# A change to a kernel

A Trainium2 kernel in raw Bass. Each change is traced through the code before it is run; then its result is given, and at the end why.

## The inputs

From the reference program:

~~~python
D_MODEL = 1024
BATCH = 1
SEQ = 256
DEPTH = 1
DEC_BATCH = 1
DEC_SEQ = 256
PAST_LEN = 128
A_HEADS = 8
A_KV_HEADS = 2
A_GROUP = A_HEADS // A_KV_HEADS
A_HEAD_DIM = 64
A_WIDTH = A_HEADS * A_HEAD_DIM
A_KV_WIDTH = A_KV_HEADS * A_HEAD_DIM
WINDOW = 128
BLOCK = 128
ROPE_DIM = A_HEAD_DIM // 4
ROPE_THETA = 500000.0
M_HEADS = 4
M_HEAD_DIM = 128
M_WIDTH = M_HEADS * M_HEAD_DIM
M_CHUNK = 128
CONV_W = 3
OFF_AQ = 0
OFF_AK = OFF_AQ + A_WIDTH
OFF_AV = OFF_AK + A_KV_WIDTH
OFF_MQ = OFF_AV + A_KV_WIDTH
OFF_MK = OFF_MQ + M_WIDTH
OFF_MV = OFF_MK + M_WIDTH
OFF_MO = OFF_MV + M_WIDTH
OFF_MG = OFF_MO + M_WIDTH
OFF_BG = OFF_MG + 4 * M_HEADS
IN_TOTAL = OFF_BG + 2 * D_MODEL
N_GROUPS = 4
EXPERTS_PER_GROUP = 4
N_EXPERTS = N_GROUPS * EXPERTS_PER_GROUP
TOP_K = 2
D_EXPERT = 512
EPS = 1e-6
NEG_BIG = -1e30
F32 = jnp.float32
kernel_name = "hybrid_bidir_swa_mlstm_hmoe_encoder"
_drawn_inputs = setup_inputs
def setup_inputs(seed: int = 0) -> dict:
    key = jax.random.key(seed)
    ks = jax.random.split(key, 32)
    D = D_MODEL
    def nrm(k, shape, scale):
        return jax.random.normal(k, shape, F32) * scale
    gate_b = jnp.concatenate([
        nrm(ks[9], (DEPTH, M_HEADS), 0.1),
        3.0 + 3.0 * jax.random.uniform(ks[10], (DEPTH, M_HEADS), F32),
        nrm(ks[11], (DEPTH, M_HEADS), 0.1),
        3.0 + 3.0 * jax.random.uniform(ks[12], (DEPTH, M_HEADS), F32),
    ], axis=-1)
    return {
        'x_prompt': nrm(ks[0], (BATCH, SEQ, D), 1.0),
        'x_sample': nrm(ks[1], (DEC_BATCH, DEC_SEQ, D), 1.0),
        'c_prompt': nrm(ks[2], (BATCH, D), 1.0),
        'c_sample': nrm(ks[3], (DEC_BATCH, D), 1.0),
        'ada_w': nrm(ks[4], (DEPTH, D, 6 * D), 0.5 * D ** -0.5),
        'ada_b': nrm(ks[5], (DEPTH, 6 * D), 0.02),
        'norm1_g': 1.0 + nrm(ks[6], (DEPTH, D), 0.02),
        'w_in': nrm(ks[7], (DEPTH, D, IN_TOTAL), D ** -0.5),
        'conv_w': nrm(ks[8], (DEPTH, CONV_W, 2 * M_WIDTH), CONV_W ** -0.5),
        'm_gate_b': gate_b,
        'attn_sink': nrm(ks[13], (DEPTH, A_HEADS), 0.5),
        'head_norm_g': 1.0 + nrm(ks[14], (DEPTH, M_WIDTH), 0.02),
        'w_up_attn': nrm(ks[15], (DEPTH, A_WIDTH, D), A_WIDTH ** -0.5),
        'w_up_mlstm': nrm(ks[16], (DEPTH, M_WIDTH, D), M_WIDTH ** -0.5),
        'w_out': nrm(ks[17], (DEPTH, D, D), D ** -0.5),
        'norm2_g': 1.0 + nrm(ks[18], (DEPTH, D), 0.02),
        'rg_w': nrm(ks[19], (DEPTH, D, N_GROUPS), D ** -0.5),
        'rg_b': nrm(ks[20], (DEPTH, N_GROUPS), 0.01),
        're_w': nrm(ks[21], (DEPTH, D, N_EXPERTS), D ** -0.5),
        're_b': nrm(ks[22], (DEPTH, N_EXPERTS), 0.01),
        'w_gate': nrm(ks[23], (DEPTH, N_EXPERTS, D, D_EXPERT), D ** -0.5),
        'w_up': nrm(ks[24], (DEPTH, N_EXPERTS, D, D_EXPERT), D ** -0.5),
        'w_down': nrm(ks[25], (DEPTH, N_EXPERTS, D_EXPERT, D), D_EXPERT ** -0.5),
        'final_norm_g': 1.0 + nrm(ks[26], (D,), 0.02),
    }
def setup_inputs(seed=0):
    import zlib
    import numpy as np
    out = dict(_drawn_inputs(seed))
    spreads = {}
    factors = {'ada_b': 3.159,
     'norm1_g': 7.478,
     'attn_sink': 8.0,
     'head_norm_g': 8.0,
     'norm2_g': 6.038,
     'rg_b': 53.536,
     're_b': 8.0,
     'final_norm_g': 7.662}
    for name, (base, spread) in spreads.items():
        noise = np.random.default_rng([zlib.crc32(name.encode()), seed]).standard_normal(out[name].shape)
        drawn = base * np.exp(spread * noise) if base else spread * noise
        out[name] = __import__('jax').numpy.asarray(drawn.astype(out[name].dtype))
    for name, factor in factors.items():
        out[name] = (out[name] * factor).astype(out[name].dtype)
    return out
~~~

## The kernel

This version passes the check below. Parts that the changes do not touch are left out, as marked.

~~~python
from contextlib import ExitStack
import numpy as np
import concourse.bass as bass
from concourse import mybir
F32 = mybir.dt.float32
I32 = mybir.dt.int32
U32 = mybir.dt.uint32
ALU = mybir.AluOpType
ACT = mybir.ActivationFunctionType
AX = mybir.AxisListType
P = 128
D = 1024
KD = D // P
REQS, SEQ = 2, 256
TOK = REQS * SEQ
TT = TOK // P
TPR = SEQ // P
COLS = 512
A_HEADS, A_KV, A_HD = 8, 2, 64
PAIRS = A_HEADS // A_KV
ROPE_DIM, ROPE_THETA = 16, 500000.0
M_HEADS, M_HD = 4, 128
KM = M_HEADS
VW = M_HD + 1
OFF_AQ, OFF_AK, OFF_MQ, OFF_MK = 0, 512, 768, 1280
OFF_MV, OFF_MO, OFF_MG, OFF_BG = 1792, 2304, 2816, 2832
N_GRP, PER_GRP = 4, 4
N_EXP = N_GRP * PER_GRP
D_EXP = 512
KF = D_EXP // P
MOE_TILES = (2 * TOK + N_EXP * (P - 1)) // P
EPS = 1e-6
BIG = 1e30
FRONT_SLOTS = 3
SCRATCH = 4096
EARLY = {"ident": (0, 128), "maskL": (128, 256), "maskU": (384, 256), "cos": (640, 256),
         "sin": (896, 256), "perm": (1152, 128)}
EARLY_W = 1280
LATE = {"tri": (0, 128), "ones": (128, 128), "iota": (256, 128), "iota4": (384, 4), "tokid": (388, 4)}
LATE_W = 392
BLOCKS = (["ada0", "ada1", "ada2", "ada3", "kvg", "aq", "mq", "mk", "mv", "mo"]
# ... lines 42 to 70 left out
def ada_groups(b, empties):
    return ([(f"ada{b}", "v"), (f"ada{b + 1}", "v")]
            + [(f"spread{b + n}.{r}", empties) for n in range(2) for r in range(REQS)])
GROUPS = list_groups()
INDEX = {name: n for n, (name, _) in enumerate(GROUPS)}
BANKS = 8
def emptied_count(name):
    n = INDEX[name]
    return sum(1 for _, e in GROUPS[:n + 1] if e == GROUPS[n][1])
LAST_USE = {"kvg": "av", "aq": "raw4", "mq": "conv3", "mk": "conv7", "mv": "mv3", "mo": "mo3",
# ... lines 81 to 83 left out
def hybrid_layer(nc, x_prompt, x_sample, c_prompt, c_sample, ada_w, ada_b, norm1_g, w_in, conv_w,
# ... lines 85 to 88 left out
    with ctx:
        def sb(name, shape, dt=F32):
            return ctx.enter_context(nc.sbuf_tensor(name, shape, dt))
        def sem(name):
            return ctx.enter_context(nc.semaphore(name))
# ... lines 94 to 104 left out
        og = sb("og", [P, TT, COLS])
# ... lines 106 to 116 left out
        small = sb("small", [P, 64])
# ... lines 118 to 125 left out
        eps = sb("eps", [P, 1])
        psum = ctx.enter_context(nc.psum_tensor("psum", [P, BANKS, COLS], F32))
        h2_rows = nc.dram_tensor("h2_rows", [TOK, D], F32, kind="Internal").ap()
        y_rows = nc.dram_tensor("y_rows", [MOE_TILES * P, D], F32, kind="Internal").ap()
        ebuf = g1b[:, :, :].rearrange("p r d -> p (r d)")[:, 0:1536].rearrange(
            "p (b d n) -> p b d n", b=2, d=2)
        crow = hm[0:REQS, 0:2, :].rearrange("p a b -> p (a b)")
        biasrow = slot3[0:REQS, 3328:3840]
        gains = slot3[0:32, 3840:3968]
        def const(name):
            a, w = EARLY[name]
            return early[:, a:a + w]
# ... lines 138 to 157 left out
        lc = {n: late[:, a:a + w] for n, (a, w) in LATE.items()}
        route = mvf[:, D + LATE_W:D + LATE_W + 640]
        h2 = pTflat.rearrange("p (b d) -> p b d", b=2)
        hmf = hm[:, :, :].rearrange("p a b -> p (a b)")
        h2T = hmf.rearrange("p (b k t) -> p b k t", b=2, k=KD)
        hTf = hT[:, :, :].rearrange("p a b -> p (a b)")
        xs = hTf[:, 0:2048].rearrange("p (b d) -> p b d", b=2)
        ybuf = hTf[:, 2048:4096].rearrange("p (b d) -> p b d", b=2)
# ... lines 166 to 171 left out
        junk = g1b[:, 1, :]
        sqjunk = hTf[:, 0:1024]
        pair = [mqkf[:, n * D:(n + 1) * D] for n in range(4)]
        ids = sb("ids", [P, 24], U32)
        pos = sb("pos", [P, TT, 2], U32)
        topw = sb("topw", [P, TT, 2])
        tile_expert = sb("tile_expert", [1, 24], I32)
        hot_place = [pTflat[:, n * P:(n + 1) * P] for n in range(2 * TT)]
        hot_tile = [route[:, 256 + n * 24:280 + n * 24] for n in range(2 * TT)]
        moe_slot = [slot3[:, :], slots45[:, 0, :], front_ring[:, 1, :], slots45[:, 1, :],
                    front_ring[:, 2, :], front_ring[:, 0, :]]
        landed = [sem(f"landed{i}") for i in range(FRONT_SLOTS)]
# ... lines 184 to 218 left out
        onehots_ready = sem("onehots_ready")
        hot_slots_ready = sem("hot_slots_ready")
        tiles_ready = sem("tiles_ready")
        xs_landed = [sem(f"xs_landed{i}") for i in range(2)]
        xT_full = sem("xT_full")
        xT_act = sem("xT_act")
        xT_dve = sem("xT_dve")
        gate_full = sem("gate_full")
        up_full = sem("up_full")
        silu_done = sem("silu_done")
        he_ready = sem("he_ready")
        heT_full = sem("heT_full")
        heT_emptied = sem("heT_emptied")
        down_full = sem("down_full")
        y_act = sem("y_act")
        y_dve = sem("y_dve")
        y_stored = [sem(f"y_stored{i}") for i in range(2)]
# ... lines 236 to 245 left out
        def block_of(name):
            n = BLOCKS.index(name)
            return front_ring[:, n % FRONT_SLOTS, :]
        def wait_block(eng, name):
            n = BLOCKS.index(name)
            eng.wait_ge(landed[n % FRONT_SLOTS], block_landed[n])
        def bank(name, width=COLS):
            return psum[:, INDEX[name] % BANKS, 0:width]
        def wait_full(eng, name):
            eng.wait_ge(psum_full, INDEX[name] + 1)
        def wait_emptied(eng, name):
            eng.wait_ge(dve_emptied if GROUPS[INDEX[name]][1] == "v" else act_emptied,
                        emptied_count(name))
        def wait_bank(eng, name):
            if INDEX[name] >= BANKS:
                wait_emptied(eng, GROUPS[INDEX[name] - BANKS][0])
        def row_bcast(ap, n=P):
            return ap.rearrange("(a n) -> a n", a=1).to_broadcast([n, ap.shape[0]])
        block = ctx.enter_context(nc.Block())
        @block.sync
        def _(sp):
            for r in range(REQS):
# ... lines 268 to 278 left out
            for n, name in enumerate(BLOCKS):
# ... lines 280 to 298 left out
                if name == "kvg":
                    sp.dma_start(dst[:, :, 256:272],
                                 w_in[0, :, OFF_MG:OFF_MG + 16].rearrange("(k p) n -> p k n", p=P)
                                 ).then_inc(done, 16)
            def expert(s):
                return sp.value_load(tile_expert[0:1, bass.ds(s, 1)], min_val=0, max_val=N_EXP - 1)
            def load_in(e, q, which):
                w = (w_gate, w_up)[which]
                sp.dma_start(moe_slot[3 * q + which],
                             w[0, bass.ds(e, 1)].rearrange("e (p k) n -> (e p) (k n)", k=KD)
                             ).then_inc(moe_landed[3 * q + which], 16)
            def load_down(e, q):
                sp.dma_start(moe_slot[3 * q + 2],
                             w_down[0, bass.ds(e, 1)].rearrange("e (p k) n -> (e p) (k n)", k=KF)
                             ).then_inc(moe_landed[3 * q + 2], 16)
            sp.wait_ge(tiles_ready, 1)
            before = expert(0)
            load_in(before, 0, 0)
            wait_full(sp, "wo3.1")
            load_in(before, 0, 1)
            e = expert(1)
            load_in(e, 1, 0)
            wait_full(sp, "ada11")
            load_in(e, 1, 1)
            load_down(before, 1)
            def tile_loads(s, q, first=False):
                e, before = expert(s), expert(s - 1)
                sp.wait_ge(gate_full, s - 1)
                load_in(e, q, 0)
                sp.wait_ge(up_full, s - 1)
                load_in(e, q, 1)
                if not first:
                    sp.wait_ge(down_full, s - 2)
                load_down(before, q)
            tile_loads(2, 0, first=True)
            with sp.Fori(3, MOE_TILES, 2) as s:
                tile_loads(s, 1)
                tile_loads(s + 1, 0)
            last = MOE_TILES - 1
            e = expert(last)
            sp.wait_ge(down_full, last - 1)
            load_down(e, (last + 1) % 2)
        @block.tensor
        def _(pe):
            def chunks(name):
                return block_of(name).rearrange("p (k n) -> p k n", k=KD)
            def product(name, out, lhs, rhs, count, finish=True):
                for k in range(count):
                    mm = pe.matmul(out, lhs(k), rhs(k), start=(k == 0), stop=(k == count - 1))
                if finish:
                    mm.then_inc(psum_full, 1)
            def columns_out(name, block_name, col):
                wait_bank(pe, name)
                w = chunks(block_name)
                product(name, bank(name), lambda k: w[:, k, col:col + P], lambda k: hT[:, k, :], KD)
            def tokens_out(name, block_name, t, cols=COLS):
                wait_bank(pe, name)
                w = chunks(block_name)
                product(name, bank(name, cols), lambda k: hT[:, k, t * P:(t + 1) * P],
                        lambda k: w[:, k, 0:cols], KD)
            def transposes(name, srcs, idn=None):
                wait_bank(pe, name)
                out = bank(name).rearrange("p (n t) -> p n t", t=P)
                for n, s in enumerate(srcs):
                    mm = pe.transpose(out[:, n, :], s, ident)
                mm.then_inc(psum_full, 1)
            def ada(b):
                name = f"ada{b}"
                wait_block(pe, name)
                wait_bank(pe, name)
                w = chunks(name)
                product(name, bank(name)[0:REQS, :], lambda k: cT[:, k, :], lambda k: w[:, k, :], KD)
            def mod_turn(b):
                name = f"modT{b}"
                wait_bank(pe, name)
                wait_emptied(pe, f"ada{b}")
                for c in range(4):
                    mm = pe.transpose(bank(name)[:, c * REQS:(c + 1) * REQS],
                                      modrow[:, b % 2, c * P:(c + 1) * P], ident[0:REQS, 0:REQS])
                mm.then_inc(psum_full, 1)
            def ada_pair(b):
                ada(b)
                ada(b + 1)
                for n in range(2):
                    wait_emptied(pe, f"ada{b + n}")
                    for r in range(REQS):
                        name = f"spread{b + n}.{r}"
                        wait_bank(pe, name)
                        pe.matmul(bank(name), ident[0:REQS, r:r + 1].to_broadcast([REQS, P]),
                                  modrow[:, (b + n) % 2, :], start=True, stop=True).then_inc(psum_full, 1)
# ... lines 389 to 419 left out
            def swap(n):
                wait_bank(pe, f"swap{n}")
                wait_emptied(pe, f"raw{n}")
                pe.matmul(bank(f"swap{n}"), perm, raw[n % 2], start=True, stop=True).then_inc(psum_full, 1)
# ... lines 424 to 453 left out
            def branch_gate(c):
                if c % 4 == 0:
                    wait_block(pe, f"bg{c // 4}")
                columns_out(f"bg{c}", f"bg{c // 4}", (c % 4) * P)
# ... lines 458 to 507 left out
            def turn_probs(b):
                pe.wait_ge(probs_ready, b + 1)
                for n in range(4):
                    transposes(f"pT{b}.{n}", [probs[:, b % 2, 2 * n + i // 2, (i % 2) * P:(i % 2 + 1) * P]
                                              for i in range(4)])
# ... lines 513 to 600 left out
            def weights(q, part, k):
                return moe_slot[3 * q + part].rearrange("p (k n) -> p k n", k=k)
            def turn_x(s, q, nth):
                pe.wait_ge(xs_landed[q], 16 * nth)
                v = xs[:, q, :].rearrange("t (p k) -> t k p", k=KD)
                for k in range(KD):
                    mm = pe.transpose(psum[:, 3 + k // 4, (k % 4) * P:(k % 4 + 1) * P], v[:, k, :], ident)
                mm.then_inc(xT_full, 1)
            def expand(s, q, nth, part):
                w = weights(q, part, KD)
                out, done = (bank_gate, gate_full) if part == 0 else (bank_up, up_full)
                pe.wait_ge(moe_landed[3 * q + part], 16 * nth)
                for k in range(KD):
                    mm = pe.matmul(out, xsT[:, k, :], w[:, k, :], start=(k == 0), stop=(k == KD - 1))
                mm.then_inc(done, 1)
            def turn_he(q):
                v = he[:, q, :].rearrange("t (p k) -> t k p", k=KF)
                for k in range(KF):
                    mm = pe.transpose(bank_heT[:, k * P:(k + 1) * P], v[:, k, :], ident)
                mm.then_inc(heT_full, 1)
            def contract(q, nth):
                w = weights(q, 2, KF)
                pe.wait_ge(moe_landed[3 * q + 2], 16 * nth)
                for h in range(2):
                    for k in range(KF):
                        mm = pe.matmul(psum[:, 5 + h, :], heT[:, k, :], w[:, k, h * COLS:(h + 1) * COLS],
                                       start=(k == 0), stop=(k == KF - 1))
                mm.then_inc(down_full, 1)
# ... lines 629 to 633 left out
            def tile_step(s, q, fills, fills_down, first=False):
                turn_x(s, q, fills)
                pe.wait_ge(he_ready, s)
                turn_he(1 - q)
                pe.wait_ge(xT_act, s + 1)
                pe.wait_ge(xT_dve, s + 1)
                pe.wait_ge(silu_done, s)
                expand(s, q, fills, 0)
                expand(s, q, fills, 1)
                pe.wait_ge(heT_emptied, s)
                if not first:
                    pe.wait_ge(y_act, s - 1)
                    pe.wait_ge(y_dve, s - 1)
                contract(q, fills_down)
            tile_step(1, 1, 1, 1, first=True)
            tile_step(2, 0, 2, 1)
            with pe.Fori(1, (MOE_TILES - 1) // 2) as i:
                tile_step(i * 2 + 1, 1, i + 1, i + 1)
                tile_step(i * 2 + 2, 0, i + 2, i + 1)
            last = MOE_TILES - 1
            pe.wait_ge(he_ready, last + 1)
            turn_he(last % 2)
            pe.wait_ge(heT_emptied, last + 1)
            pe.wait_ge(y_act, last)
            pe.wait_ge(y_dve, last)
            contract((last + 1) % 2, (last + 1) // 2 + (last + 1) % 2)
        @block.scalar
        def _(act):
            steps = [0]
            def link(ins):
                steps[0] += 1
                ins.then_inc(act_chain, 1)
                act.wait_ge(act_chain, steps[0])
# ... lines 667 to 696 left out
            def copy_raw(n):
                wait_full(act, f"raw{n}")
                if n >= 2:
                    wait_emptied(act, f"swap{n - 2}")
                act.activation(raw[n % 2], bank(f"raw{n}"), ACT.Copy).then_inc(act_emptied, 1)
# ... lines 702 to 712 left out
            for t in range(TT):
                wait_full(act, f"mv{t}")
                act.activation(mvb[:, t, :, 0:M_HD], bank(f"mv{t}").rearrange("p (h e) -> p h e", h=M_HEADS),
                               ACT.Copy).then_inc(act_emptied, 1)
            wait_full(act, "gateT")
            act.activation(gateT[:, 0], bank("gateT", 32).rearrange("p (d t h) -> p d t h", d=2, t=TT), ACT.Copy)
            act.activation(gateT[:, 1], bank("gateT", 64)[:, 32:64].rearrange("p (d t h) -> p d t h", d=2, t=TT),
                           ACT.Exp).then_inc(act_emptied, 1)
            for t in range(TT):
                wait_full(act, f"mo{t}")
                act.activation(og[:, t, :], bank(f"mo{t}"), ACT.Tanh, scale=0.5).then_inc(act_emptied, 1)
            def branch_gate(c):
                wait_full(act, f"bg{c}")
                act.activation(bgate[:, c, :], bank(f"bg{c}"), ACT.Tanh, scale=0.5).then_inc(act_emptied, 1)
            def softmax_exp(b):
                act.wait_ge(negmax_ready, b + 1)
                st = stat[:, b % 2]
                for h in range(A_HEADS):
                    act.activation(probs[:, b % 2, h, :], probs[:, b % 2, h, :], ACT.Exp,
                                   bias=st[:, 1, h:h + 1], accum_out=st[:, 3, h:h + 1])
                act.activation(st[:, 4, :], st[:, 2, :], ACT.Exp).then_inc(probs_ready, 1)
            def decay_exp(u):
                wait_emptied(act, f"mrow{u}")
                act.activation(ebuf[:, u % 2], ebuf[:, u % 2], ACT.Exp).then_inc(decay_ready, 1)
# ... lines 737 to 753 left out
            def spread(b, dst, scale):
                for n in range(2):
                    for r in range(REQS):
                        name = f"spread{b + n}.{r}"
                        wait_full(act, name)
                        act.activation(dst[:, r, n * COLS:(n + 1) * COLS], bank(name), ACT.Copy,
                                       scale=scale).then_inc(act_emptied, 1)
# ... lines 761 to 786 left out
            act.activation(route[:, 80:100], route[:, 80:100], ACT.Exp).then_inc(gate_exp, 1)
            def empty_x():
                act.activation(xsT[:, 0:4, :], psum[:, 3, :].rearrange("p (k t) -> p k t", k=4), ACT.Copy
                               ).then_inc(xT_act, 1)
            def silu(q):
                act.activation(sg[:, q, :], psum[:, 0, :], ACT.Silu).then_inc(silu_done, 1)
            def empty_he():
                act.activation(heT, psum[:, 2, :].rearrange("p (k t) -> p k t", k=KF), ACT.Copy
                               ).then_inc(heT_emptied, 1)
            def empty_y(q):
                act.activation(ybuf[:, q, 0:COLS], psum[:, 5, :], ACT.Copy).then_inc(y_act, 1)
            def store_y(s, q):
                act.dma_start(y_rows[bass.ds(s * P, P), :], ybuf[:, q, :]).then_inc(y_stored[q], 16)
            act.wait_ge(xT_full, 1)
            empty_x()
            act.wait_ge(gate_full, 1)
            silu(0)
            act.wait_ge(xT_full, 2)
            empty_x()
            act.wait_ge(heT_full, 1)
            empty_he()
            act.wait_ge(gate_full, 2)
            silu(1)
            act.wait_ge(down_full, 1)
            empty_y(0)
            act.wait_ge(y_act, 1)
            act.wait_ge(y_dve, 1)
            store_y(0, 0)
            act.wait_ge(xT_full, 3)
            empty_x()
            act.wait_ge(heT_full, 2)
            empty_he()
            act.wait_ge(gate_full, 3)
            act.wait_ge(he_ready, 1)
            silu(0)
            act.wait_ge(down_full, 2)
            empty_y(1)
            act.wait_ge(y_act, 2)
            act.wait_ge(y_dve, 2)
            store_y(1, 1)
            with act.Fori(1, (MOE_TILES - 1) // 2) as i:
                for n in range(2):
                    q = (1 + n) % 2
                    s = i * 2 + (1 + n)
                    act.wait_ge(xT_full, s + 1)
                    empty_x()
                    act.wait_ge(heT_full, s)
                    empty_he()
                    act.wait_ge(gate_full, s + 1)
                    act.wait_ge(he_ready, s - 1)
                    silu(q)
                    act.wait_ge(down_full, s)
                    act.wait_ge(y_stored[1 - q], i * 16)
                    empty_y(1 - q)
                    act.wait_ge(y_act, s)
                    act.wait_ge(y_dve, s)
                    store_y(i * 2 + n, 1 - q)
            last = MOE_TILES - 1
            act.wait_ge(heT_full, last + 1)
            empty_he()
            act.wait_ge(down_full, last + 1)
            act.wait_ge(y_stored[last % 2], 16 * (last // 2))
            empty_y(last % 2)
            act.wait_ge(y_act, last + 1)
            act.wait_ge(y_dve, last + 1)
            store_y(last, last % 2)
            for t in range(TT):
                act.wait_ge(x2_ready, t + 1)
                link(act.activation(junk, xbuf[:, t, :], ACT.Square, accum_out=small[:, 48 + t:49 + t]))
                act.activation(small[:, 52 + t:53 + t], small[:, 48 + t:49 + t], ACT.Sqrt, scale=1.0 / D,
                               bias=eps[:, 0:1]).then_inc(x2_root, 1)
            for t in range(TT):
                act.wait_ge(y_ready, t + 1)
# ... lines 860 to 863 left out
        def _(dve):
            steps = [0]
            def link(ins):
                steps[0] += 1
                ins.then_inc(dve_chain, 1)
                dve.wait_ge(dve_chain, steps[0])
            def emptied(ins):
                ins.then_inc(dve_emptied, 1)
# ... lines 872 to 879 left out
            def ada_bias(b):
                name = f"ada{b}"
                wait_full(dve, name)
                dve.wait_ge(bias_landed, 16 * (b + 1))
                if b < 4 and b >= 2:
                    wait_full(dve, f"modT{b - 2}")
                elif b >= 4:
                    prev = f"modT{b - 2}" if b < 6 else f"spread{b - 2}.1"
                    wait_full(dve, prev)
                emptied(dve.tensor_tensor(modrow[:, b % 2, :], bank(name)[0:REQS, :], biasrow, ALU.add))
            def mod_turned(b):
                wait_full(dve, f"modT{b}")
                emptied(dve.tensor_copy(modT[:, b], bank(f"modT{b}")[:, 0:8].rearrange("p (c r) -> p c r", c=4)))
# ... lines 893 to 941 left out
            def scans(dst, src, first, first_op, second_op):
                for d in range(2):
                    for r in range(REQS):
                        o, i = dst[:, d, r * SEQ:(r + 1) * SEQ], src[:, d, r * SEQ:(r + 1) * SEQ]
                        a = i if first is None else first
                        if d == 1:
                            o, i, a = o[:, ::-1], i[:, ::-1], a[:, ::-1]
                        link(dve.tensor_tensor_scan(o, a, i, 0.0, first_op, second_op))
# ... lines 950 to 955 left out
            def rotate(n):
                wait_emptied(dve, f"raw{n}")
                two = lambda ap: ap.rearrange("p (r t) -> p r t", r=REQS)
                table = lambda c: const(c).rearrange("p (a t) -> p a t", a=1).to_broadcast([P, REQS, SEQ])
                link(dve.tensor_tensor(two(rot[:, n, :]), two(raw[n % 2]), table("cos"), ALU.mult))
                wait_full(dve, f"swap{n}")
                link(dve.tensor_tensor(two(tmp[:, :]), two(bank(f"swap{n}")), table("sin"), ALU.mult))
                emptied(dve.tensor_tensor(rot[:, n, :], rot[:, n, :], tmp[:, :], ALU.add))
                wait_emptied(dve, f"swap{n}")
            def conv(c):
                wait_full(dve, f"conv{c}")
                if c >= 2:
                    dve.wait_ge(conv_done, c - 1)
                a = acc[c % 2].rearrange("p (r t) -> p r t", r=REQS)
                u = bank(f"conv{c}").rearrange("p (r t) -> p r t", r=REQS)
                w = [gainT[:, 8 + 8 * j + c:9 + 8 * j + c] for j in range(3)]
                link(dve.tensor_scalar(a, u, w[1], None, ALU.mult))
                link(dve.scalar_tensor_tensor(out=a[:, :, 1:SEQ], in0=u[:, :, 0:SEQ - 1], scalar=w[0],
                                              in1=a[:, :, 1:SEQ], op0=ALU.mult, op1=ALU.add))
                emptied(dve.scalar_tensor_tensor(out=a[:, :, 0:SEQ - 1], in0=u[:, :, 1:SEQ], scalar=w[2],
                                                 in1=a[:, :, 0:SEQ - 1], op0=ALU.mult, op1=ALU.add))
# ... lines 977 to 1000 left out
            def decays(u):
# ... lines 1002 to 1009 left out
                L, U = const("maskL"), const("maskU")
# ... lines 1011 to 1150 left out
            def three(a, w, n=4):
                return route[:, a:a + w].rearrange("p (t n) -> p t n", n=n)
            def over(ap, n=4):
                return ap.rearrange("p (t a) -> p t a", a=1).to_broadcast([P, TT, n])
# ... lines 1155 to 1162 left out
            def first_hot(out, vals, top):
                link(dve.tensor_tensor(out, vals, over(top), ALU.is_equal))
                link(dve.tensor_tensor(out, out, iota4, ALU.mult))
                link(dve.tensor_reduce(lo, out, AX.X, ALU.min))
                link(dve.tensor_tensor(out, iota4, over(lo), ALU.is_equal))
# ... lines 1168 to 1240 left out
            for t in range(TT):
                for n in range(2):
                    link(dve.tensor_scalar(hot_place[2 * t + n], lc["iota"], place_of[:, t, n:n + 1], None, ALU.is_equal))
                    dve.tensor_scalar(hot_tile[2 * t + n], lc["iota"][:, 0:24], tile_of[:, t, n:n + 1],
                                      lc["tokid"][:, t:t + 1], ALU.is_equal, ALU.mult
                                      ).then_inc(hot_slots_ready, 1)
            te = hmf[0:1, 512:512 + 24 * N_EXP].rearrange("p (s e) -> p s e", e=N_EXP)
            tf = hmf[0:1, 1024:1048]
            link(dve.tensor_tensor(te, ends[0:1, :].rearrange("p (a e) -> p a e", a=1).to_broadcast([1, 24, N_EXP]),
                                   lc["iota"][0:1, 0:24].rearrange("p (s a) -> p s a", a=1)
                                   .to_broadcast([1, 24, N_EXP]), ALU.is_le))
            link(dve.tensor_reduce(tf, te, AX.X, ALU.add))
            dve.tensor_scalar(tile_expert[:, :], tf, float(N_EXP - 1), None, ALU.min).then_inc(tiles_ready, 1)
            wait_full(dve, "ids")
            emptied(dve.tensor_copy(ids[:, :], bank("ids", 24)))
            def empty_x():
                dve.tensor_copy(xsT[:, 4:8, :], psum[:, 4, :].rearrange("p (k t) -> p k t", k=4)
                                ).then_inc(xT_dve, 1)
            def gated(q):
                dve.tensor_tensor(he[:, q, :], sg[:, q, :], psum[:, 1, :], ALU.mult).then_inc(he_ready, 1)
            def empty_y(q):
                dve.tensor_copy(ybuf[:, q, COLS:D], psum[:, 6, :]).then_inc(y_dve, 1)
            dve.wait_ge(xT_full, 1)
            empty_x()
            dve.wait_ge(silu_done, 1)
            dve.wait_ge(up_full, 1)
            gated(0)
            for s in (1, 2):
                dve.wait_ge(xT_full, s + 1)
                empty_x()
                dve.wait_ge(silu_done, s + 1)
                dve.wait_ge(up_full, s + 1)
                dve.wait_ge(heT_full, s - 1) if s >= 2 else None
                gated(s % 2)
                dve.wait_ge(down_full, s)
                empty_y((s - 1) % 2)
            with dve.Fori(1, (MOE_TILES - 1) // 2) as i:
                for n in range(2):
                    q = (1 + n) % 2
                    s = i * 2 + (1 + n)
                    dve.wait_ge(xT_full, s + 1)
                    empty_x()
                    dve.wait_ge(silu_done, s + 1)
                    dve.wait_ge(up_full, s + 1)
                    dve.wait_ge(heT_full, s - 1)
                    gated(q)
                    dve.wait_ge(down_full, s)
                    dve.wait_ge(y_stored[1 - q], i * 16)
                    empty_y(1 - q)
            last = MOE_TILES - 1
            dve.wait_ge(down_full, last + 1)
            dve.wait_ge(y_stored[last % 2], 16 * (last // 2))
            empty_y(last % 2)
            for t in range(TT):
                a, b = pair[(2 * t) % 4], pair[(2 * t + 1) % 4]
                for n in range(2):
# ... lines 1297 to 1306 left out
                                         in1=fgain, op0=ALU.mult, op1=ALU.mult).then_inc(y_ready, 1)
        @block.gpsimd
        def _(pool):
            with nc.allow_non_contiguous_dma(reason="router weights"):
                pool.dma_start(router_w[:, :, 0:4], rg_w[0].rearrange("(k p) n -> p k n", p=P)).then_inc(router_landed, 16)
                pool.dma_start(router_w[:, :, 4:20], re_w[0].rearrange("(k p) n -> p k n", p=P)).then_inc(router_landed, 16)
            for b in range(12):
                if b >= 1:
                    wait_emptied(pool, f"ada{b - 1}")
                pool.dma_start(biasrow, ada_b[:, b * COLS:(b + 1) * COLS].to_broadcast([REQS, COLS])
                               ).then_inc(bias_landed, 16)
                if b == 5:
                    wait_full(pool, "oT3")
                    for r in range(REQS):
                        pool.dma_start(xbuf[:, 2 * r:2 * r + 2, :],
                                       x_in[r][0].rearrange("(t p) d -> p t d", p=P)).then_inc(x_again, 16)
                    wait_full(pool, "num7.1")
                    pool.dma_start(gain2, row_bcast(norm2_g[0])).then_inc(late_landed, 16)
                    pool.dma_start(late, late_consts).then_inc(late_landed, 16)
                if b == 9:
                    for t in range(TT):
                        pool.wait_ge(h2_ready, t + 1)
                        pool.dma_start(h2_rows[t * P:(t + 1) * P, :], h2[:, t % 2, :]).then_inc(h2_stored[t % 2], 16)
            wait_emptied(pool, "wo3.1")
            pool.dma_start(fgain, row_bcast(final_norm_g)).then_inc(fgain_landed, 16)
            for b in range(2):
                pool.wait_ge(h2_stored[b], 16 * (TT // 2))
            wait_emptied(pool, "ids")
            for s in range(MOE_TILES):
                if s >= 2:
                    pool.wait_ge(xT_full, s - 1)
                pool.indirect_dma_start(xs[:, s % 2, :], None, h2_rows,
                                        bass.IndirectOffsetOnAxis(ap=ids[:, s:s + 1], axis=0)
                                        ).then_inc(xs_landed[s % 2], 16)
            pool.wait_ge(y_stored[0], 16 * ((MOE_TILES + 1) // 2))
            pool.wait_ge(y_stored[1], 16 * (MOE_TILES // 2))
            for t in range(TT):
                for n in range(2):
                    if t >= 2:
                        pool.wait_ge(x2_ready, t - 1)
                    pool.indirect_dma_start(pair[(2 * t + n) % 4], None, y_rows,
                                            bass.IndirectOffsetOnAxis(ap=pos[:, t, n:n + 1], axis=0)
                                            ).then_inc(pair_landed[(2 * t + n) % 4], 16)
# ... lines 1350 to 1354 left out
    def put(table, where, name, value):
        a, w = table[name]
        where[:, a:a + w] = value
# ... lines 1358 to 1382 left out
INPUTS = ["x_prompt", "x_sample", "c_prompt", "c_sample", "ada_w", "ada_b", "norm1_g", "w_in", "conv_w",
          "m_gate_b", "attn_sink", "head_norm_g", "w_up_attn", "w_up_mlstm", "w_out", "norm2_g", "rg_w",
          "rg_b", "re_w", "re_b", "w_gate", "w_up", "w_down", "final_norm_g"]
def kernel(**inputs):
# ... lines 1387 to 1391 left out
    args = [nc.dram_tensor(n, a.shape, mybir.dt.from_np(a.dtype), kind="ExternalInput").ap()
            for n, a in arrays.items()]
    for name in ("y_prompt", "y_sample"):
        args.append(nc.dram_tensor(name, (1, SEQ, D), F32, kind="ExternalOutput").ap())
# ... lines 1396 to 1399 left out
~~~

## The check

Each version is built for the chip and then run in the instruction-level simulator with its race detector on. The run must end, and the outputs must be finite and agree with the reference within bounds. A version can fail by a data race, a semaphore race, a deadlock, NaN or inf, wrong values, a read of memory that it has not written, or a refusal by the build. The simulator fills memory that was never written with NaN and refuses most reads of bytes that still belong to an earlier tile.

## Change 1, to the kernel above

~~~diff
--- before.py
+++ after.py
@@ -28,7 +28,9 @@
 N_EXP = N_GRP * PER_GRP
 D_EXP = 512
 KF = D_EXP // P
-MOE_TILES = (2 * TOK + N_EXP * (P - 1)) // P
+MAX_TILES = (2 * TOK + N_EXP * (P - 1)) // P
+MAX_PAIRS = (MAX_TILES + 1) // 2
+MIN_PAIRS = 2 * TOK // P // 2
 EPS = 1e-6
 BIG = 1e30
 FRONT_SLOTS = 3
@@ -126,7 +128,7 @@
         eps = sb("eps", [P, 1])
         psum = ctx.enter_context(nc.psum_tensor("psum", [P, BANKS, COLS], F32))
         h2_rows = nc.dram_tensor("h2_rows", [TOK, D], F32, kind="Internal").ap()
-        y_rows = nc.dram_tensor("y_rows", [MOE_TILES * P, D], F32, kind="Internal").ap()
+        y_rows = nc.dram_tensor("y_rows", [2 * MAX_PAIRS * P, D], F32, kind="Internal").ap()
         ebuf = g1b[:, :, :].rearrange("p r d -> p (r d)")[:, 0:1536].rearrange(
             "p (b d n) -> p b d n", b=2, d=2)
         crow = hm[0:REQS, 0:2, :].rearrange("p a b -> p (a b)")
@@ -172,11 +174,12 @@
         junk = g1b[:, 1, :]
         sqjunk = hTf[:, 0:1024]
         pair = [mqkf[:, n * D:(n + 1) * D] for n in range(4)]
-        ids = sb("ids", [P, 24], U32)
+        ids = sb("ids", [P, 2 * MAX_PAIRS], U32)
         pos = sb("pos", [P, TT, 2], U32)
         topw = sb("topw", [P, TT, 2])
-        tile_expert = sb("tile_expert", [1, 24], I32)
+        tile_expert = sb("tile_expert", [1, 2 * MAX_PAIRS + 1], I32)
         hot_place = [pTflat[:, n * P:(n + 1) * P] for n in range(2 * TT)]
+        ids_now = sb("ids_now", [P, 2], U32)
         hot_tile = [route[:, 256 + n * 24:280 + n * 24] for n in range(2 * TT)]
         moe_slot = [slot3[:, :], slots45[:, 0, :], front_ring[:, 1, :], slots45[:, 1, :],
                     front_ring[:, 2, :], front_ring[:, 0, :]]
@@ -219,6 +222,9 @@
         onehots_ready = sem("onehots_ready")
         hot_slots_ready = sem("hot_slots_ready")
         tiles_ready = sem("tiles_ready")
+        zeros_ready = sem("zeros_ready")
+        zeros_stored = sem("zeros_stored")
+        rows_stored = sem("rows_stored")
         xs_landed = [sem(f"xs_landed{i}") for i in range(2)]
         xT_full = sem("xT_full")
         xT_act = sem("xT_act")
@@ -261,6 +267,10 @@
                 wait_emptied(eng, GROUPS[INDEX[name] - BANKS][0])
         def row_bcast(ap, n=P):
             return ap.rearrange("(a n) -> a n", a=1).to_broadcast([n, ap.shape[0]])
+        def load_last_pair(eng):
+            eng.wait_ge(tiles_ready, 1)
+            return eng.value_load(tile_expert[0:1, 2 * MAX_PAIRS:2 * MAX_PAIRS + 1],
+                                  min_val=MIN_PAIRS - 1, max_val=MAX_PAIRS - 1)
         block = ctx.enter_context(nc.Block())
         @block.sync
         def _(sp):
@@ -311,7 +321,7 @@
                 sp.dma_start(moe_slot[3 * q + 2],
                              w_down[0, bass.ds(e, 1)].rearrange("e (p k) n -> (e p) (k n)", k=KF)
                              ).then_inc(moe_landed[3 * q + 2], 16)
-            sp.wait_ge(tiles_ready, 1)
+            last_pair = load_last_pair(sp)
             before = expert(0)
             load_in(before, 0, 0)
             wait_full(sp, "wo3.1")
@@ -321,23 +331,20 @@
             wait_full(sp, "ada11")
             load_in(e, 1, 1)
             load_down(before, 1)
-            def tile_loads(s, q, first=False):
+            def tile_loads(s, q):
                 e, before = expert(s), expert(s - 1)
                 sp.wait_ge(gate_full, s - 1)
                 load_in(e, q, 0)
                 sp.wait_ge(up_full, s - 1)
                 load_in(e, q, 1)
-                if not first:
-                    sp.wait_ge(down_full, s - 2)
+                sp.wait_ge(xT_full, s)
                 load_down(before, q)
-            tile_loads(2, 0, first=True)
-            with sp.Fori(3, MOE_TILES, 2) as s:
-                tile_loads(s, 1)
-                tile_loads(s + 1, 0)
-            last = MOE_TILES - 1
-            e = expert(last)
-            sp.wait_ge(down_full, last - 1)
-            load_down(e, (last + 1) % 2)
+            with sp.Fori(1, last_pair + 1) as i:
+                tile_loads(i * 2, 0)
+                tile_loads(i * 2 + 1, 1)
+            e = expert(last_pair * 2 + 1)
+            sp.wait_ge(down_full, last_pair * 2)
+            load_down(e, 0)
         @block.tensor
         def _(pe):
             def chunks(name):
@@ -646,17 +653,16 @@
                     pe.wait_ge(y_dve, s - 1)
                 contract(q, fills_down)
             tile_step(1, 1, 1, 1, first=True)
-            tile_step(2, 0, 2, 1)
-            with pe.Fori(1, (MOE_TILES - 1) // 2) as i:
+            last_pair = load_last_pair(pe)
+            with pe.Fori(1, last_pair + 1) as i:
+                tile_step(i * 2, 0, i + 1, i)
                 tile_step(i * 2 + 1, 1, i + 1, i + 1)
-                tile_step(i * 2 + 2, 0, i + 2, i + 1)
-            last = MOE_TILES - 1
-            pe.wait_ge(he_ready, last + 1)
-            turn_he(last % 2)
-            pe.wait_ge(heT_emptied, last + 1)
-            pe.wait_ge(y_act, last)
-            pe.wait_ge(y_dve, last)
-            contract((last + 1) % 2, (last + 1) // 2 + (last + 1) % 2)
+            pe.wait_ge(he_ready, last_pair * 2 + 2)
+            turn_he(1)
+            pe.wait_ge(heT_emptied, last_pair * 2 + 2)
+            pe.wait_ge(y_act, last_pair * 2 + 1)
+            pe.wait_ge(y_dve, last_pair * 2 + 1)
+            contract(0, last_pair + 1)
         @block.scalar
         def _(act):
             steps = [0]
@@ -718,6 +724,7 @@
             act.activation(gateT[:, 0], bank("gateT", 32).rearrange("p (d t h) -> p d t h", d=2, t=TT), ACT.Copy)
             act.activation(gateT[:, 1], bank("gateT", 64)[:, 32:64].rearrange("p (d t h) -> p d t h", d=2, t=TT),
                            ACT.Exp).then_inc(act_emptied, 1)
+            act.wait_ge(zeros_stored, 16 * 2 * (MAX_PAIRS - MIN_PAIRS))
             for t in range(TT):
                 wait_full(act, f"mo{t}")
                 act.activation(og[:, t, :], bank(f"mo{t}"), ACT.Tanh, scale=0.5).then_inc(act_emptied, 1)
@@ -795,61 +802,42 @@
                                ).then_inc(heT_emptied, 1)
             def empty_y(q):
                 act.activation(ybuf[:, q, 0:COLS], psum[:, 5, :], ACT.Copy).then_inc(y_act, 1)
-            def store_y(s, q):
-                act.dma_start(y_rows[bass.ds(s * P, P), :], ybuf[:, q, :]).then_inc(y_stored[q], 16)
             act.wait_ge(xT_full, 1)
             empty_x()
             act.wait_ge(gate_full, 1)
             silu(0)
-            act.wait_ge(xT_full, 2)
-            empty_x()
-            act.wait_ge(heT_full, 1)
+            def tile_step(s, q, stored):
+                act.wait_ge(xT_full, s + 1)
+                empty_x()
+                act.wait_ge(heT_full, s)
+                empty_he()
+                act.wait_ge(gate_full, s + 1)
+                if stored is not None:
+                    act.wait_ge(he_ready, s - 1)
+                silu(q)
+                last_row(s, 1 - q, stored)
+            def last_row(s, q, stored):
+                act.wait_ge(down_full, s)
+                if stored is not None:
+                    act.wait_ge(y_stored[q], stored * 16)
+                empty_y(q)
+                act.wait_ge(y_act, s)
+                act.wait_ge(y_dve, s)
+                act.dma_start(y_rows[bass.ds((s - 1) * P, P), :], ybuf[:, q, :]).then_inc(y_stored[q], 16)
+            tile_step(1, 1, None)
+            act.wait_ge(he_ready, 1)
+            tile_step(2, 0, None)
+            tile_step(3, 1, 1)
+            last_pair = load_last_pair(act)
+            with act.Fori(2, last_pair + 1) as i:
+                tile_step(i * 2, 0, i - 1)
+                tile_step(i * 2 + 1, 1, i)
+            act.wait_ge(heT_full, last_pair * 2 + 2)
             empty_he()
-            act.wait_ge(gate_full, 2)
-            silu(1)
-            act.wait_ge(down_full, 1)
-            empty_y(0)
-            act.wait_ge(y_act, 1)
-            act.wait_ge(y_dve, 1)
-            store_y(0, 0)
-            act.wait_ge(xT_full, 3)
-            empty_x()
-            act.wait_ge(heT_full, 2)
-            empty_he()
-            act.wait_ge(gate_full, 3)
-            act.wait_ge(he_ready, 1)
-            silu(0)
-            act.wait_ge(down_full, 2)
-            empty_y(1)
-            act.wait_ge(y_act, 2)
-            act.wait_ge(y_dve, 2)
-            store_y(1, 1)
-            with act.Fori(1, (MOE_TILES - 1) // 2) as i:
-                for n in range(2):
-                    q = (1 + n) % 2
-                    s = i * 2 + (1 + n)
-                    act.wait_ge(xT_full, s + 1)
-                    empty_x()
-                    act.wait_ge(heT_full, s)
-                    empty_he()
-                    act.wait_ge(gate_full, s + 1)
-                    act.wait_ge(he_ready, s - 1)
-                    silu(q)
-                    act.wait_ge(down_full, s)
-                    act.wait_ge(y_stored[1 - q], i * 16)
-                    empty_y(1 - q)
-                    act.wait_ge(y_act, s)
-                    act.wait_ge(y_dve, s)
-                    store_y(i * 2 + n, 1 - q)
-            last = MOE_TILES - 1
-            act.wait_ge(heT_full, last + 1)
-            empty_he()
-            act.wait_ge(down_full, last + 1)
-            act.wait_ge(y_stored[last % 2], 16 * (last // 2))
-            empty_y(last % 2)
-            act.wait_ge(y_act, last + 1)
-            act.wait_ge(y_dve, last + 1)
-            store_y(last, last % 2)
+            last_row(last_pair * 2 + 2, 1, last_pair)
+            act.wait_ge(y_stored[0], last_pair * 16 + 16)
+            act.wait_ge(y_stored[1], last_pair * 16 + 16)
+            act.activation(small[:, 56:57], eps[:, :], ACT.Copy).then_inc(rows_stored, 1)
             for t in range(TT):
                 act.wait_ge(x2_ready, t + 1)
                 link(act.activation(junk, xbuf[:, t, :], ACT.Square, accum_out=small[:, 48 + t:49 + t]))
@@ -1241,18 +1229,25 @@
             for t in range(TT):
                 for n in range(2):
                     link(dve.tensor_scalar(hot_place[2 * t + n], lc["iota"], place_of[:, t, n:n + 1], None, ALU.is_equal))
-                    dve.tensor_scalar(hot_tile[2 * t + n], lc["iota"][:, 0:24], tile_of[:, t, n:n + 1],
+                    dve.tensor_scalar(hot_tile[2 * t + n], lc["iota"][:, 0:2 * MAX_PAIRS], tile_of[:, t, n:n + 1],
                                       lc["tokid"][:, t:t + 1], ALU.is_equal, ALU.mult
                                       ).then_inc(hot_slots_ready, 1)
-            te = hmf[0:1, 512:512 + 24 * N_EXP].rearrange("p (s e) -> p s e", e=N_EXP)
-            tf = hmf[0:1, 1024:1048]
-            link(dve.tensor_tensor(te, ends[0:1, :].rearrange("p (a e) -> p a e", a=1).to_broadcast([1, 24, N_EXP]),
-                                   lc["iota"][0:1, 0:24].rearrange("p (s a) -> p s a", a=1)
-                                   .to_broadcast([1, 24, N_EXP]), ALU.is_le))
+            te = hmf[0:1, 512:512 + 2 * MAX_PAIRS * N_EXP].rearrange("p (s e) -> p s e", e=N_EXP)
+            tf = hmf[0:1, 1024:1024 + 2 * MAX_PAIRS]
+            link(dve.tensor_tensor(te, ends[0:1, :].rearrange("p (a e) -> p a e", a=1).to_broadcast([1, 2 * MAX_PAIRS, N_EXP]),
+                                   lc["iota"][0:1, 0:2 * MAX_PAIRS].rearrange("p (s a) -> p s a", a=1)
+                                   .to_broadcast([1, 2 * MAX_PAIRS, N_EXP]), ALU.is_le))
             link(dve.tensor_reduce(tf, te, AX.X, ALU.add))
-            dve.tensor_scalar(tile_expert[:, :], tf, float(N_EXP - 1), None, ALU.min).then_inc(tiles_ready, 1)
+            link(dve.tensor_scalar(tile_expert[:, 0:2 * MAX_PAIRS], tf, float(N_EXP - 1), None, ALU.min))
+            below = hmf[0:1, 1024:1024 + MAX_PAIRS - 1]
+            n_pairs = hmf[0:1, 1100:1101]
+            link(dve.scalar_tensor_tensor(out=below, in0=lc["iota"][0:1, 1:MAX_PAIRS], scalar=2.0,
+                                          in1=ends[0:1, N_EXP - 1:N_EXP].to_broadcast([1, MAX_PAIRS - 1]),
+                                          op0=ALU.mult, op1=ALU.is_lt))
+            link(dve.tensor_reduce(n_pairs, below, AX.X, ALU.add))
+            dve.tensor_copy(tile_expert[:, 2 * MAX_PAIRS:2 * MAX_PAIRS + 1], n_pairs).then_inc(tiles_ready, 1)
             wait_full(dve, "ids")
-            emptied(dve.tensor_copy(ids[:, :], bank("ids", 24)))
+            emptied(dve.tensor_copy(ids[:, :], bank("ids", 2 * MAX_PAIRS)))
             def empty_x():
                 dve.tensor_copy(xsT[:, 4:8, :], psum[:, 4, :].rearrange("p (k t) -> p k t", k=4)
                                 ).then_inc(xT_dve, 1)
@@ -1265,32 +1260,29 @@
             dve.wait_ge(silu_done, 1)
             dve.wait_ge(up_full, 1)
             gated(0)
-            for s in (1, 2):
+            def tile_step(s, q, stored):
                 dve.wait_ge(xT_full, s + 1)
                 empty_x()
                 dve.wait_ge(silu_done, s + 1)
                 dve.wait_ge(up_full, s + 1)
-                dve.wait_ge(heT_full, s - 1) if s >= 2 else None
-                gated(s % 2)
+                if stored is not None:
+                    dve.wait_ge(heT_full, s - 1)
+                gated(q)
+                last_row(s, 1 - q, stored)
+            def last_row(s, q, stored):
                 dve.wait_ge(down_full, s)
-                empty_y((s - 1) % 2)
-            with dve.Fori(1, (MOE_TILES - 1) // 2) as i:
-                for n in range(2):
-                    q = (1 + n) % 2
-                    s = i * 2 + (1 + n)
-                    dve.wait_ge(xT_full, s + 1)
-                    empty_x()
-                    dve.wait_ge(silu_done, s + 1)
-                    dve.wait_ge(up_full, s + 1)
-                    dve.wait_ge(heT_full, s - 1)
-                    gated(q)
-                    dve.wait_ge(down_full, s)
-                    dve.wait_ge(y_stored[1 - q], i * 16)
-                    empty_y(1 - q)
-            last = MOE_TILES - 1
-            dve.wait_ge(down_full, last + 1)
-            dve.wait_ge(y_stored[last % 2], 16 * (last // 2))
-            empty_y(last % 2)
+                if stored is not None:
+                    dve.wait_ge(y_stored[q], stored * 16)
+                empty_y(q)
+            tile_step(1, 1, None)
+            dve.wait_ge(heT_full, 1)
+            tile_step(2, 0, None)
+            tile_step(3, 1, 1)
+            last_pair = load_last_pair(dve)
+            with dve.Fori(2, last_pair + 1) as i:
+                tile_step(i * 2, 0, i - 1)
+                tile_step(i * 2 + 1, 1, i)
+            last_row(last_pair * 2 + 2, 1, last_pair)
             for t in range(TT):
                 a, b = pair[(2 * t) % 4], pair[(2 * t + 1) % 4]
                 for n in range(2):
@@ -1307,6 +1299,7 @@
                                          in1=fgain, op0=ALU.mult, op1=ALU.mult).then_inc(y_ready, 1)
         @block.gpsimd
         def _(pool):
+            pool.memset(og[:, 0:2, :], 0.0).then_inc(zeros_ready, 1)
             with nc.allow_non_contiguous_dma(reason="router weights"):
                 pool.dma_start(router_w[:, :, 0:4], rg_w[0].rearrange("(k p) n -> p k n", p=P)).then_inc(router_landed, 16)
                 pool.dma_start(router_w[:, :, 4:20], re_w[0].rearrange("(k p) n -> p k n", p=P)).then_inc(router_landed, 16)
@@ -1315,6 +1308,11 @@
                     wait_emptied(pool, f"ada{b - 1}")
                 pool.dma_start(biasrow, ada_b[:, b * COLS:(b + 1) * COLS].to_broadcast([REQS, COLS])
                                ).then_inc(bias_landed, 16)
+                if b == 4:
+                    pool.wait_ge(zeros_ready, 1)
+                    wait_emptied(pool, "raw1")
+                    for s in range(2 * MIN_PAIRS, 2 * MAX_PAIRS):
+                        pool.dma_start(y_rows[s * P:(s + 1) * P, :], og[:, 0:2, :]).then_inc(zeros_stored, 16)
                 if b == 5:
                     wait_full(pool, "oT3")
                     for r in range(REQS):
@@ -1329,17 +1327,22 @@
                         pool.dma_start(h2_rows[t * P:(t + 1) * P, :], h2[:, t % 2, :]).then_inc(h2_stored[t % 2], 16)
             wait_emptied(pool, "wo3.1")
             pool.dma_start(fgain, row_bcast(final_norm_g)).then_inc(fgain_landed, 16)
+            def gather(q, idx):
+                pool.indirect_dma_start(xs[:, q, :], None, h2_rows,
+                                        bass.IndirectOffsetOnAxis(ap=idx, axis=0)).then_inc(xs_landed[q], 16)
             for b in range(2):
                 pool.wait_ge(h2_stored[b], 16 * (TT // 2))
             wait_emptied(pool, "ids")
-            for s in range(MOE_TILES):
-                if s >= 2:
-                    pool.wait_ge(xT_full, s - 1)
-                pool.indirect_dma_start(xs[:, s % 2, :], None, h2_rows,
-                                        bass.IndirectOffsetOnAxis(ap=ids[:, s:s + 1], axis=0)
-                                        ).then_inc(xs_landed[s % 2], 16)
-            pool.wait_ge(y_stored[0], 16 * ((MOE_TILES + 1) // 2))
-            pool.wait_ge(y_stored[1], 16 * (MOE_TILES // 2))
+            gather(0, ids[:, 0:1])
+            gather(1, ids[:, 1:2])
+            last_pair = load_last_pair(pool)
+            with pool.Fori(1, last_pair + 1) as i:
+                for q in range(2):
+                    pool.wait_ge(xT_full, i * 2 + (q - 1))
+                    pool.tensor_copy(ids_now[:, q:q + 1], ids[:, bass.ds(i * 2 + q, 1)])
+                    pool.drain()
+                    gather(q, ids_now[:, q:q + 1])
+            pool.wait_ge(rows_stored, 1)
             for t in range(TT):
                 for n in range(2):
                     if t >= 2:
~~~

### Trace

1. Hunks in order.
   - Constants: `MAX_TILES` = 3056 // 128 = 23, `MAX_PAIRS` = 12, `MIN_PAIRS` = 4.
   - `y_rows` grows to 24 × 128 rows. `ids` stays 24 wide, `tile_expert` becomes [1, 25], and `ids_now` [P, 2] is new.
   - Semaphores `zeros_ready`, `zeros_stored` and `rows_stored` are new.
   - `load_last_pair` reads `tile_expert[24]` after `tiles_ready`.
   - sp: a run-time loop over pairs; `down_full` s-2 becomes `xT_full` s.
   - pe: a run-time loop and a new tail.
   - act: a `zeros_stored` wait before `mo`, tile steps re-cut, and a final activation that raises `rows_stored`.
   - dve: the pair count is computed and the steps re-cut.
   - pool: `og` memset, 16 zero stores, gathers through `ids_now`, and a `rows_stored` wait.

2. Pair count. `te` counts experts with `ends <= s`, so `ends` is in tiles and `ends[15]` is the total T. `below` has 11 entries, 2k < T for k = 1..11, and the sum is ceil(T/2) - 1. T = 8 gives 3, T = 9 gives 4, and T = 23 gives 11. These fit `min_val` 3 and `max_val` 11. Tiles 0..2·lp+1 (lp = `last_pair`) cover T, with at most one padded tile, whose expert is clamped to 15.

3. Does `below` destroy `tf` too early? It writes hmf 1024..1034, but `tf` was read by the linked `tensor_scalar` just before, and `link` waits for completion. `n_pairs` at 1100 lies outside `te` (512..895). The sum is linked before the `tensor_copy` that raises `tiles_ready`. Entries 0..23 of `tile_expert` were linked earlier still, so one count covers all 25 words. Both tensor inputs of the `scalar_tensor_tensor` start at partition 0, so they share a quadrant.

4. sp. Before the loop come gate/up for tiles 0 and 1 and down 0 into slot 5. Trip i=1 runs s=2 and s=3.
   - s=2: `gate_full` 1, gate of tile 2 into slot 0; `up_full` 1, up into slot 1; `xT_full` 2, down of tile 1 into slot 2.
   - s=3: `gate_full` 2, `up_full` 2, `xT_full` 3, down of tile 2 into slot 5.

   Is the dropped `down_full >= s-2` still implied? The last reader of that down slot is the contraction of tile s-3, inside PE `tile_step(s-2)`. The transpose raising `xT_full` to s belongs to `tile_step(s-1)`, later on PE. The Trainium skill states that MATMULs, of which a transpose is a mode, start and complete in program order. For s=3, `xT_full` 3 comes from tile 2's transpose, after tile 0's contraction. The order holds.

5. Could the `xT_full` wait cause a cycle? At s=2 it needs only tile 1's transpose, the first act of `tile_step(1)`, which needs `xs_landed[1]`. It needs none of the loads still to be issued. In general s needs `turn_x(s-1)`, and the loads PE must consume before that were issued in earlier calls.

   The tail waits for `down_full` 2·lp, which is tile 2·lp-1, the previous user of slot 2. It then loads tile 2·lp+1. Slot 2 receives tiles 1, 3, ..., 2·lp+1, that is lp+1 fills, and PE's tail uses `contract(0, last_pair + 1)`. The counts match.

6. pe. Trip i=1: `tile_step(2,0,2,1)` uses the second fill of xs[0] and the first of slot 2; `tile_step(3,1,2,2)` uses second fills of xs[1] and slot 5. Trip i=5: tile 10 is the sixth even tile, and down 9 is the fifth odd one, matching (6, 5). The tail transposes he[1], and tile 2·lp+1 is odd. Its `he_ready` and `heT_emptied` waits are for 2·lp+2, and its y waits are 2·lp+1.

7. act. `tile_step(1,1,None)` keeps the old order: `xT_full` 2, `heT_full` 1, `gate_full` 2, `silu(1)`, `down_full` 1, store of tile 0. Then `he_ready` 1 precedes step 2, so `sg[0]` is free before `silu(0)`. That wait moved ahead of `empty_x`, but tile 0's product depends on neither.

   Step 3: `he_ready` 2 and `y_stored[0]` 16. Trip i=2: s=4 fills slot 1 after `y_stored[1]` 16 (tile 1); s=5 fills slot 0 after 32 (tiles 0, 2). Last row: slot 1 after 16·lp, for tiles 1..2·lp-1. Each slot ends with lp+1 stores, matching both final waits. lp is at least 3, so the peeled steps are always valid.

8. dve. Step 1 writes he[1] for the first time, so it needs no `heT_full`. The explicit `heT_full` 1 covers he[0] before step 2, and step 3 waits for `heT_full` 2. `empty_y(0)` at s=3 waits for `y_stored[0]` 16, like act. `empty_x` at s waits for `xT_full` s+1, which on PE follows tile s-1's expansion, so `xsT` is free.

9. Pool gathers. For i=1 the waits are `xT_full` 1 and 2, the same as the old s-1 for s = 2 and 3. Can `ids_now[q]` be overwritten under an earlier gather? From i=2 the wait for 2i+q-1 means that tile 2i-2+q was transposed, and PE saw its `xs_landed` first, so that gather had finished. Can the gather read before the copy lands? `pool.drain()` stands between, and the Trainium skill describes a drain as waiting for the engine to go fully idle. `ids` itself is covered by `wait_emptied(pool, "ids")`. Both operands of the copy are in SBUF, which GpSimd may touch.

10. Zero rows. The memset comes first on Pool and `zeros_ready` is awaited. Tiles 8..23 give 16 stores, 256 increments, and act waits for 16·2·8 = 256 before overwriting `og`. Is there a cycle? The stores need ada3 and raw1 emptied. Raw copies precede the `mo` section on act, and the bias for ada4 is issued before the stores. No dependency returns. The source is [128, 2, 512] and the target [128, 1024]: equal counts, 4 KiB contiguous per partition. Whether the builder insists on equal ranks is not shown. Other views of `og`, if any, are in unprinted lines.

11. Zero stores against result stores, and the final read. Act waits for all zeros before issuing any row store, so DRAM writes to tiles 8 and up are ordered. `rows_stored` rises after both `y_stored` totals, and act had already waited for the zeros. Pool's pair gathers therefore follow every writer of `y_rows`, and all 24 tiles are written even when the loop ends early. `small[:, 56:57]` is within 64 columns. Its other users, if any, lie in omitted lines; later dve use would follow act's `x2_root`.

12. Weighing. All counts, slots and removed waits reconcile. The riskiest new access is the gather through the reused `ids_now`, closed by `pool.drain()` and the `xT_full` wait. What remains is builder acceptance of the mixed-rank zero store and of register-bounded loops on all engines, which no printed line contradicts. The forecast is a pass.

Verdict before the run: it passes the check (chance of passing: 77 in 100).

### Result

The version passed the check.

## Why change 1 passed

A near version was refused by the build:

~~~text
ValueError: Not accumulating in float32! This might be a precision bug. Fix or silence `with nc.allow_low_precision(reason=...):`
  line 1389, in kernel: hybrid_layer(nc, *args)
  line 848, in hybrid_layer: @block.vector
  line 1243, in _: dve.tensor_reduce(tile_expert[:, 2 * MAX_PAIRS:2 * MAX_PAIRS + 1], np_, AX.X, ALU.add
~~~

From that version to this one (the hunks that bear on the fault; 11 others are left out):

~~~diff
--- before.py
+++ after.py
@@ -266,8 +268,8 @@
         def row_bcast(ap, n=P):
             return ap.rearrange("(a n) -> a n", a=1).to_broadcast([n, ap.shape[0]])
-        def load_pairs(eng):
+        def load_last_pair(eng):
             eng.wait_ge(tiles_ready, 1)
             return eng.value_load(tile_expert[0:1, 2 * MAX_PAIRS:2 * MAX_PAIRS + 1],
-                                  min_val=MIN_PAIRS, max_val=MAX_PAIRS)
+                                  min_val=MIN_PAIRS - 1, max_val=MAX_PAIRS - 1)
         block = ctx.enter_context(nc.Block())
         @block.sync
@@ -1237,12 +1240,13 @@
             link(dve.tensor_reduce(tf, te, AX.X, ALU.add))
             link(dve.tensor_scalar(tile_expert[:, 0:2 * MAX_PAIRS], tf, float(N_EXP - 1), None, ALU.min))
-            np_ = hmf[0:1, 1024:1024 + MAX_PAIRS]
-            link(dve.scalar_tensor_tensor(out=np_, in0=lc["iota"][0:1, 0:MAX_PAIRS], scalar=2.0,
-                                          in1=ends[0:1, N_EXP - 1:N_EXP].to_broadcast([1, MAX_PAIRS]),
+            below = hmf[0:1, 1024:1024 + MAX_PAIRS - 1]
+            n_pairs = hmf[0:1, 1100:1101]
+            link(dve.scalar_tensor_tensor(out=below, in0=lc["iota"][0:1, 1:MAX_PAIRS], scalar=2.0,
+                                          in1=ends[0:1, N_EXP - 1:N_EXP].to_broadcast([1, MAX_PAIRS - 1]),
                                           op0=ALU.mult, op1=ALU.is_lt))
-            dve.tensor_reduce(tile_expert[:, 2 * MAX_PAIRS:2 * MAX_PAIRS + 1], np_, AX.X, ALU.add
-                              ).then_inc(tiles_ready, 1)
+            link(dve.tensor_reduce(n_pairs, below, AX.X, ALU.add))
+            dve.tensor_copy(tile_expert[:, 2 * MAX_PAIRS:2 * MAX_PAIRS + 1], n_pairs).then_inc(tiles_ready, 1)
             wait_full(dve, "ids")
-            emptied(dve.tensor_copy(ids[:, :], bank("ids", 24)))
+            emptied(dve.tensor_copy(ids[:, :], bank("ids", 2 * MAX_PAIRS)))
             def empty_x():
                 dve.tensor_copy(xsT[:, 4:8, :], psum[:, 4, :].rearrange("p (k t) -> p k t", k=4)
~~~

The change needs an integer pair count in `tile_expert`, which is declared `I32`, and the count is a sum. That is where the build refused the near version. The rule comes from the message: the builder rejects an add reduction whose result is not float32 unless `nc.allow_low_precision` silences it.

The near version wrote `dve.tensor_reduce(tile_expert[:, 2 * MAX_PAIRS:2 * MAX_PAIRS + 1], np_, AX.X, ALU.add`, straight into that integer word, and the message names this line. This version runs `link(dve.tensor_reduce(n_pairs, below, AX.X, ALU.add))` and then `dve.tensor_copy(...)` into the integer word.

`n_pairs` is a slice of `hmf`. The declaration of `hm` is left out, but `sb` defaults to F32 and the sum into `tf`, another slice of `hmf`, built in the earlier kernel. That kernel likewise summed into `tf` and converted with `ALU.min`.

The sum is at most 11, so the conversion is exact. `link` completes the sum before the copy, and `tiles_ready` rises on the copy. Dropping k = 0 makes the value the last pair, which matches the bounds `MIN_PAIRS - 1` and `MAX_PAIRS - 1`. The near build stopped at this refusal, so its execution was not run.

On a chip. No chip run of this version is shown, and a pass in the simulator leaves that open.

The trace in hindsight. The forecast was right. Step 3 came nearest to the deciding place: it noted "The sum is linked before the `tensor_copy`", but asked about ordering, overlap and start partitions, not about the type the sum accumulates in, which the near version's refusal turned on. Step 2's counts recompute: T = 8 gives 3, 9 gives 4, 23 gives 11. 

Step 10 left open whether the builder accepts source and target of unequal rank, and step 12 the loops bounded by registers; the pass settles both for this builder. Steps 10 and 11 rested partly on left-out uses of `og` and `small`; the run shows no fault there, though those lines stay unseen.

To carry over. When a change adds a sum whose result is needed as an integer, check the dtype of the reduction's output: accumulate into a float32 tile, wait for it, then convert with a separate copy.
